# A change to a kernel

A Trainium2 kernel in Tile. Each change is traced through the code before it is run; then its result is given, and at the end why.

## The inputs

From the reference program:

~~~python
D_MODEL = 1024
BATCH = 1
SEQ = 1024
DEPTH = 1
GRID_W = 64
CTX_LEN = 256
HEAD_DIM = 64
ROPE_THETA = 10000.0
NORM_EPS = 1e-6
F32 = jnp.float32
A_HEADS = 4
A_QK = HEAD_DIM
A_V = 2 * HEAD_DIM
A_QBLOCK = 128
B_HEADS = 4
B_DK = HEAD_DIM // 2
B_DV = HEAD_DIM
B_GATE_RANK = 16
B_GATE_TAU = 16.0
B_CHUNK = 64
C_HEADS = 4
C_DH = HEAD_DIM
NA_ROWS = 8
NA_COLS = 16
A_WIDTH = A_HEADS * A_V
B_WIDTH = B_HEADS * B_DV
C_WIDTH = C_HEADS * C_DH
MIX_WIDTH = A_WIDTH + B_WIDTH + C_WIDTH
IN_SIZES = (A_HEADS * 2 * A_QK, A_HEADS * 2 * A_QK, A_WIDTH,
            B_HEADS * B_DK, B_HEADS * B_DK, B_WIDTH, B_WIDTH, 2 * B_GATE_RANK,
            C_WIDTH, C_WIDTH, C_WIDTH)
IN_WIDTH = sum(IN_SIZES)
N_GROUPS = 4
EXPERTS_PER_GROUP = 8
N_EXPERTS = N_GROUPS * EXPERTS_PER_GROUP
TOP_K = 2
EXPERT_HIDDEN = 512
MOE_BLOCK = 128
kernel_name = 'hybrid_prefix_diffusion_trunk'
_drawn_inputs = setup_inputs
def setup_inputs(seed: int = 0) -> dict:
    key = jax.random.key(seed)
    ks = jax.random.split(key, 23)
    D = D_MODEL
    def nrm(k, shape, s):
        return jax.random.normal(k, shape, F32) * s
    return {
        'x': nrm(ks[0], (BATCH, SEQ, D), 1.0),
        'c': nrm(ks[1], (BATCH, D), 1.0),
        'ctx': nrm(ks[2], (BATCH, CTX_LEN, D), 1.0),
        'c_ctx': nrm(ks[3], (D,), 1.0),
        'w_mod': nrm(ks[4], (DEPTH, D, 6 * D), 0.5 * D ** -0.5),
        'b_mod': nrm(ks[5], (DEPTH, 6 * D), 0.02),
        'norm1_g': 1.0 + nrm(ks[6], (DEPTH, D), 0.02),
        'norm2_g': 1.0 + nrm(ks[7], (DEPTH, D), 0.02),
        'w_in': nrm(ks[8], (DEPTH, D, IN_WIDTH), D ** -0.5),
        'w_out': nrm(ks[9], (DEPTH, MIX_WIDTH, D), MIX_WIDTH ** -0.5),
        'diff_lambda': nrm(ks[10], (DEPTH, 4, A_QK), 0.1),
        'diff_sub_g': 1.0 + nrm(ks[11], (DEPTH, A_V), 0.02),
        'gla_w_decay': nrm(ks[12], (DEPTH, 2, B_GATE_RANK, B_HEADS * B_DK), B_GATE_RANK ** -0.5),
        'gla_b_decay': nrm(ks[13], (DEPTH, 2, B_HEADS * B_DK), 0.1),
        'gla_norm_g': 1.0 + nrm(ks[14], (DEPTH, B_DV), 0.02),
        'na_rel_bias': nrm(ks[15], (DEPTH, C_HEADS, 2 * NA_ROWS - 1, 2 * NA_COLS - 1), 0.02),
        'w_router_group': nrm(ks[16], (DEPTH, D, N_GROUPS), D ** -0.5),
        'b_router_group': nrm(ks[17], (DEPTH, N_GROUPS), 0.01),
        'w_router_expert': nrm(ks[18], (DEPTH, D, N_EXPERTS), D ** -0.5),
        'b_router_expert': nrm(ks[19], (DEPTH, N_EXPERTS), 0.01),
        'w_expert_up': nrm(ks[20], (DEPTH, N_EXPERTS, D, 2 * EXPERT_HIDDEN), D ** -0.5),
        'w_expert_down': nrm(ks[21], (DEPTH, N_EXPERTS, EXPERT_HIDDEN, D), EXPERT_HIDDEN ** -0.5),
        'final_g': 1.0 + nrm(ks[22], (D,), 0.02),
    }
def setup_inputs(seed=0):
    import zlib
    import numpy as np
    out = dict(_drawn_inputs(seed))
    spreads = {}
    factors = {'norm1_g': 8.0,
     'norm2_g': 4.216,
     'diff_lambda': 3.938,
     'diff_sub_g': 29.65,
     'gla_w_decay': 2.784,
     'gla_b_decay': 7.327,
     'gla_norm_g': 8.0,
     'na_rel_bias': 184.585,
     'b_router_group': 21.416,
     'b_router_expert': 21.74,
     'final_g': 24.428}
    for name, (base, spread) in spreads.items():
        noise = np.random.default_rng([zlib.crc32(name.encode()), seed]).standard_normal(out[name].shape)
        drawn = base * np.exp(spread * noise) if base else spread * noise
        out[name] = jnp.asarray(drawn.astype(out[name].dtype))
    for name, factor in factors.items():
        out[name] = (out[name] * factor).astype(out[name].dtype)
    return out
~~~

## The kernel

This version passes the check below. Parts that the changes do not touch are left out, as marked.

~~~python
import numpy as np
from contextlib import ExitStack
import concourse.bass as bass
import concourse.tile as tile
from concourse import mybir
from concourse.bass import ds
F32 = mybir.dt.float32
F32R = mybir.dt.float32r
I32 = mybir.dt.int32
U32 = mybir.dt.uint32
AF = mybir.ActivationFunctionType
OP = mybir.AluOpType
AX = mybir.AxisListType
PSUM = bass.MemoryType.PSUM
DRAM = bass.MemoryType.DRAM
D = 1024
T = 1024
L = 256
TL = T + L
NT = 8
NTL = 10
EPS = 1e-6
E = 32
H = 512
CAP = 128
SP = 3
BP1, BET, BHT, BH2, BX1, BPEV = 2, 1, 1, 2, 2, 2
IH2 = 4
QENG = "avva"
ENG = "vvpvvppvapvapvvv"
W = [75.41, 40.8, 46.34, 55.14, 99.69, 109.74, 95.03]
RE = 7
RW = 34
# ... lines 34 to 46 stand in the diff
h.2.2 a.2.0 a.1.1 h.4.0 a.2.1 h.0.2 h.4.1 S.3.0 a.3.0 h.3.2 a.3.1 C.3 S.3.1 h.5.1 h.5.0 h.4.2 w a.4.1 S.3.4 h.6.1
# ... lines 48 to 54 stand in the diff
v.31 p3.6 place.4 router.5 nb.7 p2.6 norm2.6 ma.7 q1a.7 h0.6 h1.6 q0a.7 mb.7 q0b.7 table.4 q1b.7 choose.5 router.6
a0.7 h0.7 a1.7 rank.5 h1.7 norm2.7 choose.6 place.5 router.7 table.5 rank.6 place.6 H.7 choose.7 rank.7 table.6
place.7 table.7
"""
def body(nc, tc, d, tap=None, upto=None):
    tap = tap or {}
    ctx = ExitStack()
    def out_tap(name, ap):
        if name in tap:
            nc.sync.dma_start(tap[name], ap)
    def dmab(t, src):
        nc.sync.dma_start(t, src)
    G = ctx.enter_context(tc.tile_pool(name="G", bufs=1))
    DR = ctx.enter_context(tc.tile_pool(name="DR", bufs=1, space=DRAM))
    QS = DR.tile([4, 32, 8, T], F32, name="QS")
    KS = DR.tile([4, 32, 8, TL], F32, name="KS")
    VA = DR.tile([TL, 512], F32, name="VA")
    CQ = DR.tile([2, 128, T], F32, name="CQ")
    CK = DR.tile([2, 128, TL], F32, name="CK")
    VN = DR.tile([TL, 256], F32, name="VN")
    MR = DR.tile([2, 4, 512], F32, name="MR")
    H2 = DR.tile([T, D], F32, name="H2")
# ... lines 77 to 82 stand in the diff
        ri, vi = r.bitcast(I32), v.bitcast(I32)
        yield eng.tensor_scalar(ri, vi, -0.5, 1597463007.0, op0=OP.mult, op1=OP.add)
        for _ in range(3):
            yield eng.tensor_mul(t, r, r)
            if eng is nc.vector:
                yield eng.scalar_tensor_tensor(t, t, -0.5, v, op0=OP.mult, op1=OP.mult)
                yield eng.scalar_tensor_tensor(r, t, 1.5, r, op0=OP.add, op1=OP.mult)
            else:
                yield eng.tensor_mul(t, t, v)
                yield eng.tensor_scalar(t, t, -0.5, 1.5, op0=OP.mult, op1=OP.add)
                yield eng.tensor_mul(r, r, t)
    def eng(c):
        return {"v": nc.vector, "p": nc.gpsimd}[c]
    def copy(c, o, i):
        nc.scalar.copy(o, i) if c == "a" else eng(c).tensor_copy(o, i)
    def run(g):
        for _ in g:
            pass
    def rsqrt(v, r, t, eng=nc.vector):
        run(rsqrt_steps(v, r, t, eng))
    def bcast_rows(src_row_ap, n):
        return bass.AP(tensor=src_row_ap.tensor, offset=src_row_ap.offset, ap=[[0, 128], [1, n]])
# ... lines 105 to 109 left out
    wps = [None, WP.enter_context(tc.tile_pool(name="wa", bufs=1, side="right"))]
    BQ = ExitStack()
    bq = BQ.enter_context(tc.tile_pool(name="bq", bufs=1, side="right"))
    qbT = bq.tile([128, T], F32, name="qbT")
# ... lines 114 to 118 left out
    wps[0] = HP.enter_context(tc.tile_pool(name="wb", bufs=1))
# ... lines 120 to 123 left out
    def load_w(c0, later=False):
        wp = wps[turns.pop(0)]
        wh = wp.tile([128, 8, 256], F32R, name="wh")
        wl = wp.tile([128, 8, 256], F32R, name="wl")
        def parts():
            for z in range(2):
                s = slice(4 * z, 4 * z + 4)
# ... lines 131 to 133 left out
                nc.scalar.copy(wh[:, s], raw)
# ... lines 135 to 147 left out
    ps1 = P1.enter_context(tc.tile_pool(name="ps1", bufs=2, space=PSUM))
# ... lines 149 to 155 left out
    nc.scalar.activation(ce, cc, AF.Exp, scale=-1.0)
# ... lines 157 to 190 left out
        pr = ps1.tile([128, 512], F32, name="pt")
# ... lines 192 to 196 left out
    def mod_cols(i, a=None, row=None):
        pm = ps1.tile([128, 2, 2, 2], F32, name="pm", bufs=1)
        for m in range(2):
            for j in range(2):
                cs = slice(128 * j, 128 * j + 128)
# ... lines 202 to 230 left out
    def h_make(k, ci):
        t0, n = TCH[ci]
        s = 1 if ci == 2 else 0
        pt = ps1.tile([128, 512], F32, name="pt")
# ... lines 235 to 241 left out
    def qk_add(k, ci):
        t0, n = TCH[ci]
        ks = [int(x[0]) for x in pieces if int(x[1]) == ci]
# ... lines 245 to 253 left out
    rows, sums, wst = {}, {}, {}
# ... lines 255 to 287 left out
    for (c, ci), ps in pq.items():
# ... lines 289 to 315 left out
    st, late = {}, {}
    def proj_t(wh, wl, c, t0, n):
        ps = pj.tile([128, 512], F32, name="pj")
# ... lines 319 to 328 left out
        ps = pj.tile([128, 512], F32, name="pj")
# ... lines 330 to 358 left out
    def job_tok(dst, off):
        def f(wh, wl):
            for t in range(NTL):
                ps = yield from proj_k(wh, wl, t, 256)
                ev = st["p"].tile([128, 512], F32, name="e32")[:, :256]
# ... lines 364 to 381 left out
    def job_a(isq, p):
        def f(wh, wl):
            for t0, n in TCH[:2 if isq else 3]:
# ... lines 385 to 387 left out
                if t0 < T:
                    C_, S_ = st["cos"][:, t0:t0 + n], st["sin"][:, t0:t0 + n]
                    rs = []
                    for x, y, op in ((pa, pb, OP.subtract), (pb, pa, OP.add)):
                        t1 = st["p"].tile([128, 512], F32, name="t1")
                        t2 = st["p"].tile([128, 512], F32, name="t2")
# ... lines 394 to 401 left out
                for z, r in enumerate(rs):
# ... lines 403 to 411 left out
                    dst = QS if isq else KS
# ... lines 413 to 416 left out
    ST = ExitStack()
    def stage_a():
        ST.__exit__(None, None, None)
        ST2 = ST.enter_context(ExitStack())
        rp = ST2.enter_context(tc.tile_pool(name="rp", bufs=1))
        st["cos"] = rp.tile([128, T], F32, name="cosT")
# ... lines 423 to 430 left out
        w, job, before = nxt, job_rb, None
# ... lines 432 to 454 left out
        live = set(range(len(gens)))
# ... lines 456 to 466 left out
    mm = SM.enter_context(tc.tile_pool(name="mm", bufs=1))
    PB = ExitStack()
    pb = PB.enter_context(tc.tile_pool(name="pb", bufs=1, space=PSUM))
# ... lines 470 to 507 left out
        pt = pb.tile([128, 512], F32, name="pl", bufs=2)
        nc.tensor.transpose(pt[:32, :128], bmT, ident)
        rows = mm.tile([32, 128], F32, name="rows")
# ... lines 511 to 514 left out
    def gen_s():
        S1 = ExitStack()
        bs = S1.enter_context(tc.tile_pool(name="bs", bufs=1, side="right"))
# ... lines 518 to 550 left out
        bs = S2.enter_context(tc.tile_pool(name="bt", bufs=2, side="right"))
        grow = bs.tile([128, 256], F32, name="grow", bufs=1)
        dmab(grow, bass.AP(tensor=d["gla_g"].tensor, offset=d["gla_g"].offset, ap=[[0, 128], [0, 4], [1, 64]]))
# ... lines 554 to 594 left out
                cur = bs.tile([128, 64], F32, name="s0")
# ... lines 596 to 606 left out
        for n_, (z, (c0, c1, seq)) in enumerate(flat):
# ... lines 608 to 627 left out
    def gen_l():
# ... lines 629 to 641 left out
        def prep(g, lv, hm, n_):
# ... lines 643 to 645 left out
            if hm:
# ... lines 647 to 650 left out
                ev = eqt.rearrange("p (n u i) -> p n u i", u=2, i=hm)
# ... lines 652 to 682 left out
        def products(g, lv, hm, K, Q):
# ... lines 684 to 689 left out
            if hm <= 32:
                x_ = 1 if hm == 32 else 0
                pl = pb.tile([128, 512], F32, name="pl", bufs=2)[:, :GT * 128].rearrange("p (a b) -> p a b", b=32)
                for c in range(GT):
                    for j in range(4):
                        s0, t0 = c * 128 + 32 * j, c * 128 + 32 * (j ^ x_)
# ... lines 696 to 708 left out
            else:
                pl = pb.tile([128, 512], F32, name="pl", bufs=2).rearrange("p (a b) -> p a b", b=64)
                for c in range(GT):
                    for u in range(2):
                        s0, t0 = c * 128 + 64 * u, c * 128 + 64 * (1 - u)
# ... lines 714 to 757 left out
        def readout(g):
# ... lines 759 to 771 left out
            def turn(cg, c):
                pt = pb.tile([128, 512], F32, name="pl", bufs=2)
# ... lines 774 to 776 left out
            for c in range(GT):
                cg = g * GT + c
                o3 = oB[:, c, :].rearrange("p (a b) -> p a b", b=64)
# ... lines 780 to 792 left out
        for n_, (g, lv, hm) in enumerate(levels):
# ... lines 794 to 809 left out
    def gen_c():
# ... lines 811 to 863 left out
                s = c2.tile([128, 640], F32, name="cs", bufs=3)
# ... lines 865 to 876 left out
        def trans(hp_, w, j):
            s = prob[hp_, w][j]
            pt = pc.tile([128, 640], F32, name="cps")
# ... lines 880 to 900 left out
        for n_ in range(len(pairs) + 2):
# ... lines 902 to 916 left out
    def mrow(i):
        return bass.AP(tensor=mrf.tensor, offset=mrf.offset + i * D, ap=[[0, 128], [1, D]])
# ... lines 919 to 921 left out
    def wout_part(k, hi, lo, raw):
        wout_hi(k, hi, raw)
        wout_lo(k, hi, lo, raw)
    def wout_lo(k, hi, lo, raw):
        nc.vector.tensor_sub(lo[:, k, :], raw, hi[:, k, :].bitcast(F32))
    def wout_hi(k, hi, raw):
        nc.scalar.copy(hi[:, k, :], raw)
    def wout_early(row):
        hi = wps[1].tile([128, 8, 256], F32R, name="wh").rearrange("p (k a) f -> p k (a f)", k=2)
        lo = wps[1].tile([128, 8, 256], F32R, name="wl").rearrange("p (k a) f -> p k (a f)", k=2)
        for k in range(2):
# ... lines 933 to 937 left out
            eng(ENG[13]).tensor_mul(raw, raw, m2)
            wout_part(k, hi, lo, raw)
        return hi, lo
    def wout(row):
        o3 = late["o3"]
        hi = o3.tile([128, 2, D], F32R, name="whh")
        lo = o3.tile([128, 2, D], F32R, name="whl")
        for k in range(2):
            raw = o3.tile([128, D], F32, name="raw", bufs=2)
            dmab(raw, d["w_out"][row + 128 * k:row + 128 * k + 128, :])
            eng(ENG[14]).tensor_mul(raw, raw, late["m2"])
            wout_part(k, hi, lo, raw)
        return hi, lo
    def gen_o(rows_of, hi, lo, last=False):
        o1, x1 = late["o1"], late["x1"]
        for t in range(NT):
            mix = rows_of(t)
            mh = o1.tile([128, 2, 128], F32R, name="mh", bufs=2)
            ml = o1.tile([128, 2, 128], F32R, name="ml", bufs=2)
            nc.scalar.copy(mh, mix)
            eng(ENG[15]).tensor_sub(ml, mix, mh.bitcast(F32))
            for n in range(2):
                cs = slice(512 * n, 512 * n + 512)
                ps = pj.tile([128, 512], F32, name="pj")
                for k in range(2):
                    nc.tensor.matmul(ps, lhsT=mh[:, k, :], rhs=hi[:, k, cs], start=(k == 0), stop=False)
                    nc.tensor.matmul(ps, lhsT=mh[:, k, :], rhs=lo[:, k, cs], start=False, stop=False)
                    nc.tensor.matmul(ps, lhsT=ml[:, k, :], rhs=hi[:, k, cs], start=False, stop=(k == 1))
                nc.vector.tensor_add(x1[:, t, cs], ps, x1[:, t, cs])
                if last and n:
                    nc.scalar.dma_start(X1[t * 128:(t + 1) * 128, :], x1[:, t, :])
                yield 1.3
    Xp = tc.tile_pool(name="Xp", bufs=1)
    rws, early = [], []
    Rp = ExitStack()
    A = ExitStack()
    O1 = ExitStack()
    qtl = {}
    def load_q(t, g):
        q = qtl[t, g] = late["aq"].tile([128, 2, 4, 128], F32R, name="aq")
        for z in range(2):
            src = QS[2 * z:2 * z + 2].rearrange("z i q t -> (z i) q t")[:, 4 * g:4 * g + 4, t * 128:(t + 1) * 128]
            for half in range(2):
                dmab(q[64 * half:64 * half + 64, z].bitcast(F32), src)
    def last_steps():
        ST.__exit__(None, None, None)
        HP.__exit__(None, None, None)
        late["xp"] = xp = Xp.__enter__()
        late["tabs"] = (xp.tile([128, 192], F32, name="iot"), xp.tile([128, 2, NT], F32, name="gate"),
                        xp.tile([128, NT, 9], F32, name="gmx"), xp.tile([128, 2, NT], F32, name="eid"),
# ... lines 988 to 994 stand in the diff
        late["aq"] = A.enter_context(tc.tile_pool(name="aq", bufs=2))
        late["o1"] = o1 = O1.enter_context(tc.tile_pool(name="o1", bufs=1))
        late["x1"] = x1 = O1.enter_context(tc.tile_pool(name="x1", bufs=1)).tile([128, NT, D], F32, name="x1")
        for t in range(NT):
            dmab(x1[:, t, :], d["x"][t * 128:(t + 1) * 128, :])
    def load_a():
        aps = late["aps"]
        late["kk"] = kk = [aps[i // 2].tile([128, TL], F32R, name=f"ak{i}") for i in range(8)]
        late["va"] = va = [aps[h].tile([128, NTL, 128], F32, name=f"av{h}") for h in range(4)]
        vsrc = VA.rearrange("(t p) f -> p t f", p=128)
        load_q(0, 0)
        for h in range(4):
            for i in (2 * h, 2 * h + 1):
                dmab(kk[i].bitcast(F32), KS.rearrange("z i q t -> (z i) q t")[:, i, :])
            dmab(va[h], vsrc[:, :, 128 * h:128 * h + 128])
# ... lines 1010 to 1018 left out
    mixC = McS.__enter__().tile([128, 2, T], F32, name="mixC")
    CS = ExitStack()
    c2 = CS.enter_context(tc.tile_pool(name="c2", bufs=2, side="right"))
    pc = CS.enter_context(tc.tile_pool(name="pc", bufs=2, space=PSUM))
    merge((main, W[5]), (gen_c(), W[6]))
    out_tap("mixB", mixB.rearrange("p t j q -> p j t q"))
    out_tap("mixC", mixC)
    CS.__exit__(None, None, None)
    O3 = ExitStack()
    late["o3"] = O3.enter_context(tc.tile_pool(name="o3", bufs=1, side="right"))
# ... lines 1029 to 1038 left out
    if upto == "o1":
        nc.sync.dma_start(d["out"], X1)
# ... lines 1041 to 1044 left out
    xp, kk, va = late["xp"], late["kk"], late["va"]
    iot, gate, gmx, eid, rk, sidx, gidx, sido, gido, bexp, novt, lg, run_, acc, g01 = late["tabs"]
    dmab(iot, d["iota"])
    cio, cio99, cgrp = iot[:, 0:128], iot[:, 128:160], iot[:, 160:192]
    V = nc.vector
    a2 = A.enter_context(tc.tile_pool(name="a2", bufs=2))
# ... lines 1051 to 1053 left out
    rws.extend(Rp.enter_context(tc.tile_pool(name=f"rw{i}", bufs=1, side="right")) for i in range(RE))
# ... lines 1055 to 1062 left out
    dmab(lamv, bass.AP(tensor=dl.tensor, offset=dl.offset, ap=[[0, 128], [64, 4], [1, 64]]))
# ... lines 1064 to 1114 left out
    def ring():
        rws.append(rws.pop(0))
        return rws[-1].tile([128, D], F32, name="wraw")
# ... lines 1118 to 1136 left out
        nc.scalar.activation(p_, u.s[m], AF.Exp, bias=u.nm[:, m:m + 1], accum_out=accu)
    def a_mix(u):
        nm, (p0, p1) = u.nm, u.p
# ... lines 1140 to 1142 left out
    def a_trans(u, c0, nn):
        if c0 == 0:
            u.eT = a2.tile([128, TL], F32, name="eT", bufs=BET)
        pt = apt()
# ... lines 1147 to 1162 left out
    class Til:
# ... lines 1164 to 1167 left out
        def small(self, name, shape, bufs=2):
            return w2.tile([128] + shape, F32, name=name, bufs=bufs)
        def norm(self, a=0, b=4):
            ss = self.ss[:, :, a:b]
            v = self.small("nv", [4])[:, :b - a]
            r = self.small("nr", [2, 4])[:, :, :b - a]
            W = self.eng
            if W is V:
                yield V.scalar_tensor_tensor(v, ss[:, 1], EPS, ss[:, 1], op0=OP.mult, op1=OP.mult)
                yield V.scalar_tensor_tensor(v, ss[:, 0], 1.0 / 128, v, op0=OP.mult, op1=OP.add)
            else:
                yield W.tensor_mul(v, ss[:, 1], ss[:, 1])
                yield W.tensor_scalar(v, v, EPS, None, op0=OP.mult)
                yield W.tensor_scalar(r[:, 1], ss[:, 0], 1.0 / 128, None, op0=OP.mult)
                yield W.tensor_add(v, v, r[:, 1])
            yield from rsqrt_steps(v, r[:, 0], r[:, 1], W)
            for h in range(a, b):
                yield W.tensor_scalar(self.oA[:, h, :], self.oA[:, h, :], r[:, 0, h - a:h - a + 1], None, op0=OP.mult)
        def mixt(self, a=0, b=4):
# ... lines 1187 to 1189 left out
            pt = apt()
# ... lines 1191 to 1196 left out
            cs = slice(128 * a, 128 * b)
            nc.scalar.activation(self.m[:, cs], pt[:, cs], AF.Copy, scale=gsub)
            nc.scalar.copy(self.mh[:, cs], self.m[:, cs])
        def low(self, a=0, b=4, eng=nc.gpsimd):
            cs = slice(128 * a, 128 * b)
            eng.tensor_sub(self.ml[:, cs], self.m[:, cs], self.mh[:, cs].bitcast(F32))
        def proj_heads(self, ps, n, k0, k1):
            cs = slice(512 * n, 512 * n + 512)
# ... lines 1205 to 1209 left out
        def add_x1(self, ps, n):
# ... lines 1211 to 1213 left out
            cs = slice(512 * n, 512 * n + 512)
# ... lines 1215 to 1217 left out
        def proj(self, n, ps=None):
            ps = apt()[:, :256] if ps is None else ps
            cs = slice(256 * n, 256 * n + 256)
# ... lines 1221 to 1225 left out
            if self.t < NT - 2:
                ev = self.small("pev", [256], BPEV)
# ... lines 1228 to 1253 left out
        def late_h2(self):
            h2, x, r = self.h2, self.x1, self.r2[:, 0:1]
            rows = slice(self.t * 128, (self.t + 1) * 128)
# ... lines 1257 to 1265 left out
        def ht(self, g, pt=None, eng=None):
            if g == 0:
                self.hT = w2.tile([128, D], F32, name="hT", bufs=BHT).rearrange("p (a b) -> p a b", a=8)
            pt = apt() if pt is None else pt
# ... lines 1270 to 1331 left out
        def table(self, pt, out=None):
# ... lines 1333 to 1357 left out
    man.enter_context(tc.manual_schedule(engines={ET.PE, ET.DVE, ET.Activation}))
    t4, t5, t6, t7 = tl[4:]
    raws = {}
    for i in range(DRAIN):
# ... lines 1362 to 1378 left out
        if 8 <= i < 8 + RE:
            early.append(rws[i - 8].tile([128, D], F32, name="wraw"))
            e_, k_ = divmod(i - 8, 8)
# ... lines 1382 to 1415 left out
        if "rank" in todo:
            t_ = todo["rank"]
# ... lines 1418 to 1421 left out
        if "router" in todo:
            t_ = todo["router"]
# ... lines 1424 to 1438 left out
    def last_step(what, n):
        t_ = tl[min(n, NT - 1)]
        if what in ("s0", "s1"):
# ... lines 1442 to 1446 left out
        elif what in ("x0", "x1"):
# ... lines 1448 to 1450 left out
        elif what in ("T0", "T4"):
# ... lines 1452 to 1472 left out
        elif what in ("p0", "p1", "p2", "p3"):
# ... lines 1474 to 1480 left out
        elif what in ("a0", "a1"):
            t_.add_x1(St[0], int(what[1]))
        elif what in ("h0", "h1"):
# ... lines 1484 to 1488 left out
        elif what == "H":
            t_.late_h2()
        elif what == "rank":
            t_.rank(places[n])
        elif what == "place":
            run(t_.place())
        elif what == "table":
            t_.table(apt(), sidx if n == 7 else None)
    for x in LAST.split():
        what, n = x.split(".")
        last_step(what, int(n))
    def slot_rows(s_, g_):
        V.tensor_scalar(g_, s_, 1024 * 8 + T - 1, None, op0=OP.bitwise_and)
    V.tensor_scalar(g01, sidx[:, 0:2], T - 1, None, op0=OP.bitwise_and)
    slot_rows(sidx, gidx)
    ptot = apt()[:, :E]
# ... lines 1505 to 1508 left out
    if upto == "out":
        out_tap("lg", lg)
        out_tap("H2", H2)
    O2.__exit__(None, None, None)
    def overflow_tables(cid):
        def bc(ap2, n):
            return ap2[:, :, None].to_broadcast([128, NT, n])
        def rt_(name, shape, dt=F32, bufs=1):
            return e1.tile([128] + shape, dt, name=name, bufs=bufs)
        ge = rt_("ge", [NT, 4])
        V.tensor_tensor(ge, lg[:, :, 0:4], bc(gmx[:, :, 0], 4), op=OP.subtract)
# ... lines 1520 to 1523 left out
        V.tensor_reduce(pg, ge, axis=AX.X, op=OP.add)
# ... lines 1525 to 1532 left out
        ds_ = rt_("ds", [NT])
        V.tensor_scalar(ds_, dd, 1.0, None, op0=OP.add)
# ... lines 1535 to 1537 left out
        V.tensor_mul(gate[:, 0, :], ds_, pg)
# ... lines 1539 to 1541 left out
        V.tensor_mul(gate[:, 1, :], ds_, pg)
        yield
        ci32 = rt_("ci32", [E], I32)
        V.tensor_scalar(ci32, run_, 127.0, None, op0=OP.add)
        yield
        V.tensor_scalar(ci32, ci32, 7, None, op0=OP.arith_shift_right)
        yield
        ob = rt_("ob", [E])
        V.tensor_copy(ob, ci32)
        yield
        V.tensor_scalar(ob, ob, -1.0, 0.0, op0=OP.add, op1=OP.max)
        yield
        oin = rt_("oin", [E])
        one_ = rt_("one_", [E])
        nc.gpsimd.memset(one_, 1.0)
        yield
        V.tensor_tensor_scan(oin, one_, ob, 0.0, op0=OP.mult, op1=OP.add)
        yield
# ... lines 1560 to 1566 stand in the diff
                        op=OP.is_le)
        yield
        bs = e1.tile([1, NOV], F32, name="bs")
        V.tensor_reduce(bs, be, axis=AX.X, op=OP.add)
        yield
        V.tensor_scalar(bs, bs, float(E - 1), None, op0=OP.min)
        yield
        V.tensor_copy(bexp, bs)
        yield
        OH = rt_("OH", [NT, E])
        col = rt_("col", [2, NT])
        for j in range(2):
            V.tensor_tensor(OH, cio99[:, None, :].to_broadcast([128, NT, E]), bc(eid[:, j, :], E), op=OP.is_equal)
            yield
            V.tensor_tensor(OH, OH, oex[:, None, :].to_broadcast([128, NT, E]), op=OP.mult)
            yield
            V.tensor_reduce(col[:, j, :], OH, axis=AX.X, op=OP.add)
            yield
        ri = rt_("ri", [2, NT], I32)
        rq = rt_("rq", [2, NT])
        sl = rt_("sl", [2, NT])
        V.tensor_copy(ri, rk)
        yield
        V.tensor_scalar(ri, ri, 7, None, op0=OP.arith_shift_right)
# ... lines 1591 to 1593 left out
        V.scalar_tensor_tensor(sl, rq, -128.0, rk, op0=OP.mult, op1=OP.add)
# ... lines 1595 to 1597 left out
        V.tensor_scalar(rq, rq, 0.0, -999.0, op0=OP.is_equal, op1=OP.mult)
# ... lines 1599 to 1601 left out
        ptab = pe.tile([128, 4, 128], F32, name="ept")
        ptf = ptab.rearrange("p a b -> p (a b)")[:, :NOV]
        hot = {}
        for n_ in range(2 * NT + 2):
            if n_ > 1:
                m_ = n_ - 2
                nc.tensor.matmul(ptf, lhsT=hot[m_][0], rhs=hot[m_][1], start=(m_ == 0), stop=(m_ == 2 * NT - 1))
            if n_ < 2 * NT:
                j, t = divmod(n_, NT)
                hot[n_] = rt_("ohr", [128], bufs=3), rt_("ohc", [NOV], bufs=3)
                V.tensor_scalar(hot[n_][0], cio, sl[:, j, t:t + 1], None, op0=OP.is_equal)
                yield
                V.tensor_scalar(hot[n_][1], cio[:, :NOV], col[:, j, t:t + 1], cid[:, j, t:t + 1], op0=OP.is_equal, op1=OP.mult)
                yield
        V.tensor_scalar(sido, ptf, 8192.0, None, op0=OP.add)
        yield
        slot_rows(sido, gido)
    Ex = ExitStack()
    rws = [Ex.enter_context(tc.tile_pool(name=f"rw{i}", bufs=1)) for i in range(RE, RW)] + rws
    sp = Ex.enter_context(tc.tile_pool(name="sp", bufs=SP))
    e1 = Ex.enter_context(tc.tile_pool(name="e1", bufs=1))
    e2 = Ex.enter_context(tc.tile_pool(name="e2", bufs=2))
    pe = Ex.enter_context(tc.tile_pool(name="pe", bufs=2, space=PSUM))
    pd = Ex.enter_context(tc.tile_pool(name="pd", bufs=1, space=PSUM))
    m5 = e1.tile([128, D], F32, name="m5")
    xgs = [e1.tile([128, D], F32, name=f"xg{i}") for i in range(2)]
    gU, gU01, sU = gidx.bitcast(U32), g01.bitcast(U32), sidx.bitcast(U32)
    def e_load(src, n):
        out = []
        for kk in range(n):
            out.append(ring())
            nc.sync.dma_start(out[kk], src[:, kk, :])
        return out
    def split(raw):
        hi = sp.tile([128, D], F32R, name="whi")
        lo = sp.tile([128, D], F32R, name="wlo")
        nc.scalar.copy(hi, raw)
        nc.vector.tensor_sub(lo, raw, hi.bitcast(F32))
        return hi, lo
    def e_gather(gi_, xg):
        nc.gpsimd.indirect_dma_start(out=xg, out_offset=None, in_=H2,
                                     in_offset=bass.IndirectOffsetOnAxis(ap=gi_, axis=0),
                                     bounds_check=T - 1, oob_is_err=False)
    def x_tiles():
        return (e2.tile([128, 8, 128], F32R, name="xh", bufs=1), e2.tile([128, 8, 128], F32R, name="xl", bufs=1))
    def e_turn(src, n, h, l, g):
        pt = pe.tile([128, 4, 128], F32, name="ept")
        for i in range(4):
            nc.tensor.transpose(pt[:, i, :], src[:, (4 * g + i) * 128:(4 * g + i + 1) * 128], ident)
        gs = slice(4 * g, 4 * g + 4)
        nc.scalar.copy(h[:, gs, :], pt)
        nc.vector.tensor_sub(l[:, gs, :], pt, h[:, gs, :].bitcast(F32))
    def e_mm(ps, k, nk, w, a):
        hi, lo = w
        ah, al = a
        for n in range(2):
            cs = slice(512 * n, 512 * n + 512)
            nc.tensor.matmul(ps[:, cs], lhsT=ah[:, k, :], rhs=hi[:, cs], start=(k == 0), stop=False)
            nc.tensor.matmul(ps[:, cs], lhsT=ah[:, k, :], rhs=lo[:, cs], start=False, stop=False)
            nc.tensor.matmul(ps[:, cs], lhsT=al[:, k, :], rhs=hi[:, cs], start=False, stop=(k == nk - 1))
    def e_silu(pu):
        sg = e2.tile([128, 512], F32, name="sg", bufs=1)
        nc.scalar.activation(sg, pu[:, 0:512], AF.Sigmoid)
        nc.vector.tensor_mul(sg, sg, pu[:, 0:512])
        nc.vector.tensor_mul(sg, sg, pu[:, 512:])
        return sg
    def a_tiles():
        return (e2.tile([128, 4, 128], F32R, name="ah", bufs=1), e2.tile([128, 4, 128], F32R, name="al", bufs=1))
# ... lines 1670 to 1683 stand in the diff
        kind, e = blocks[b]
        if j < RE:
            loaded[j] = early[j]
        else:
            loaded[j] = ring()
# ... lines 1689 to 1707 stand in the diff
        for j in range(RW):
            load_tile(j)
# ... lines 1710 to 1723 stand in the diff
        e_turn(xgs[0], 8, *xs[0], 1)
        for j in range(1, SP):
            split_next(j)
        e_gather(gU[:, 2:3], xgs[0])
        nc.scalar.dma_start(m5, mrow(3))
        cid2 = e1.tile([128, 2, NT], F32, name="cid2")
# ... lines 1730 to 1745 stand in the diff
                ps = (pe.tile([128, D], F32, name="epu"), None)[0] if kind == 0 else pd.tile([128, D], F32, name="epy")
# ... lines 1747 to 1823 stand in the diff
    ctx.close()
LAM_INIT = 0.8 - 0.6 * 1.0
_SIZES = (512, 512, 512, 128, 128, 256, 256, 32, 256, 256, 256)
_OFF = [0]
for _s in _SIZES:
    _OFF.append(_OFF[-1] + _s)
def _columns():
    o = dict(zip(("qa", "ka", "va", "qb", "kb", "vb", "rb", "gb", "qn", "kn", "vn"), _OFF))
    r = np.arange
    def rot(base):
        out = []
        for p in range(2):
            for lo in (0, 16):
                for q in range(4):
                    b = base + (4 * p + q) * 64
                    out += [b + lo + r(16), b + 32 + lo + r(16)]
# ... lines 1840 to 1844 left out
    for _, c in parts:
        offs.append(n)
        n += len(c)
    return np.concatenate([c for _, c in parts]), tuple(offs)
PERM, OFFS = _columns()
def _constants():
    f4 = np.float32
    p = np.arange(128)
    c = {"ident": np.eye(128, dtype=f4)}
    inv = np.power(f4(10000.0), -(np.arange(16, dtype=f4) / f4(16))).astype(f4)
    t = np.arange(T)
    ang = np.concatenate([(t // 64).astype(f4)[:, None] * inv, (t % 64).astype(f4)[:, None] * inv], 1).T.astype(f4)
# ... lines 1857 to 1860 left out
    for hm in (1, 2, 4, 8, 16):
        r = p[:, None] % 32
        masks.append((r // (2 * hm) == q[None] // (2 * hm)) & (r // hm != q[None] // hm))
# ... lines 1864 to 1866 left out
    for w in range(8):
# ... lines 1868 to 1870 left out
        rs, cs = np.clip(r - 4, 0, 8), np.clip(q - 8, 0, 48)
        kr, kc = r0 + np.arange(12), c0 + np.arange(32)
        okr = (kr[None] >= rs[:, None]) & (kr[None] < rs[:, None] + 8)
        okc = (kc[None] >= cs[:, None]) & (kc[None] < cs[:, None] + 16)
# ... lines 1875 to 1877 left out
    c["iota"] = np.tile(np.concatenate([io, io[:E] - 99, io[:E] // 8 - 99]), (128, 1)).astype(f4)
# ... lines 1879 to 1881 left out
def prepare(x, c, ctx, c_ctx, w_mod, b_mod, norm1_g, norm2_g, w_in, w_out, diff_lambda, diff_sub_g, gla_w_decay,
            gla_b_decay, gla_norm_g, na_rel_bias, w_router_group, b_router_group, w_router_expert, b_router_expert,
            w_expert_up, w_expert_down, final_g):
# ... lines 1885 to 1929 left out
~~~

## The check

Each version is built for the chip and then run in the instruction-level simulator with its race detector on. The run must end, and the outputs must be finite and agree with the reference within bounds. A version can fail by a data race, a semaphore race, a deadlock, NaN or inf, wrong values, a read of memory that it has not written, or a refusal by the build. The simulator fills memory that was never written with NaN and refuses most reads of bytes that still belong to an earlier tile. Tile gives a tile its slot at its first write; tiles of one tag take their slots in the order in which the code first writes them, while other ready work may be reordered; a deadlock over slots is found when the kernel is built.

## Change 1, to the kernel above

~~~diff
--- before.py
+++ after.py
@@ -34,13 +34,13 @@
 NOV = 16
 TCH = [(0, 512), (512, 512), (1024, 256)]
 NSLOT = (E + NOV) * CAP
+HOLD = 2
 def stage_names():
     return ["mod", "proj", "b", "c", "a", "out", "route", "moe"]
 LAGS = dict(norm=1, mixt=3, p0=4, p1=5, p2=6, p3=7, norm2=7, ht0=8, ht1=9, router=10, rank=12, table=14)
 DRAIN = 30
 LATE = 3
 HL = 1
-XE = 4
 START = """
 Lx.0.4 Lm.0 Lx.4.8 R.0 Lm.1 Lw q.3 q.2 q.1 C.0 q.0 x.0.4 w q.5 q.6 q.7 q.4 h.0.0 x.4.8 a.0.0
 R.1 h.1.0 Lx.8.10 C.1 q.9 h.2.0 h.3.1 Lm.2 R.2 q.8 h.0.1 h.1.1 x.8.10 Lm.3 C.2 h.2.1 h.3.0 a.1.0 a.0.1 h.1.2
@@ -48,7 +48,7 @@
 S.3.2 a.4.0 h.6.0 a.5.0 h.7.0 a.4.2 a.1.2 h.7.1 a.2.2 a.6.0 a.7.0 h.6.2 h.5.2 a.6.1 h.7.2 S.3.3 S.3.6 S.3.5 a.3.2 a.7.1
 a.5.1 a.5.2 N a.7.2 a.6.2 S.3.7 a.0.2
 """
-FINAL = "t2 s0 s1 r01 o0 t3 o1 r23 t4 t5 o2 r45 t7 t6 o4 u5 r6 r7 o7 o3 o6"
+FINAL = "p0 p1 p2 a0 p3 a1 p4 a2 p5 n0 a3 p6 n2 a4 p7 o0 o1 a5 n4 o2 o3 a6 a7 o4 o5 N6 o6 o7"
 LAST = """
 s0.30 T0.28 table.3 m.29 s1.30 x1.30 T4.28 p2.5 T8.28 T0.29 x0.30 v.28 s0.31 T4.29 s1.31 m.30 x0.31 T8.29 router.4
 choose.4 p3.5 mixt.6 v.29 norm2.5 T0.30 T8.30 x1.31 m.31 T4.30 v.30 p0.6 na.7 rank.4 T0.31 T4.31 T8.31 h0.5 h1.5 p1.6
@@ -77,6 +77,7 @@
     X1 = DR.tile([T, D], F32, name="X1")
     YS = DR.tile([2 * T, D], F32, name="YS")
     TB = DR.tile([NSLOT, 1], I32, name="TB")
+    GTE = [DR.tile([T, 1], F32, name=f"GTE{i}") for i in range(HOLD)]
     ident = G.tile([128, 128], F32, name="ident")
     dmab(ident, d["ident"])
     def rsqrt_steps(v, r, t, eng):
@@ -988,7 +989,7 @@
                         xp.tile([128, 2, NT], F32, name="rk"), xp.tile([128, E], I32, name="sidx"),
                         xp.tile([128, E], I32, name="gidx"), xp.tile([128, NOV], I32, name="sido"),
                         xp.tile([128, NOV], I32, name="gido"), xp.tile([1, NOV], I32, name="bexp"),
-                        xp.tile([1, 1], I32, name="novt"), xp.tile([128, NT, 36], F32, name="lg"),
+                        xp.tile([1, 2], I32, name="novt"), xp.tile([128, NT, 36], F32, name="lg"),
                         xp.tile([128, E], F32, name="run"), xp.tile([128, E], F32, name="acc"),
                         xp.tile([128, 2], I32, name="g01"))
         late["aps"] = [A.enter_context(tc.tile_pool(name=f"ap{h}", bufs=1)) for h in range(4)]
@@ -1560,7 +1561,9 @@
         oex = rt_("oex", [E])
         V.tensor_sub(oex, oin, ob)
         yield
-        V.tensor_copy(novt, oin[0:1, E - 1:E])
+        V.tensor_copy(novt[:, 0:1], oin[0:1, E - 1:E])
+        yield
+        V.tensor_scalar(novt[:, 1:2], oin[0:1, E - 1:E], 1.0, None, op0=OP.min)
         yield
         be = e1.tile([1, NOV, E], F32, name="be")
         V.tensor_tensor(be, oin[0:1, None, :].to_broadcast([1, NOV, E]), cio[0:1, :NOV, None].to_broadcast([1, NOV, E]),
@@ -1670,14 +1673,19 @@
     def e_scatter(py, si_, last=False):
         y = e2.tile([128, D], F32, name="y", bufs=2)
         if last:
-            nc.vector.tensor_mul(y, py, m5)
+            nc.scalar.copy(y[:, 0:512], py[:, 0:512])
+            nc.vector.tensor_copy(y[:, 512:], py[:, 512:])
         else:
             nc.scalar.copy(y, py)
-            nc.gpsimd.tensor_mul(y, y, m5)
+        return y_scatter(y, si_)
+    def y_scatter(y, si_):
         return nc.gpsimd.indirect_dma_start(out=YS, out_offset=bass.IndirectOffsetOnAxis(ap=si_, axis=0),
                                             in_=y, in_offset=None, bounds_check=2 * T - 1, oob_is_err=False)
-    blocks = [x for e in range(E) for x in ((0, e), (1, e - 1)) if x[1] >= 0] + [(1, E - 1)]
+    ME = E - HOLD
+    blocks = [x for e in range(ME) for x in ((0, e), (1, e - 1)) if x[1] >= 0] + [(1, ME - 1)]
+    blocks += [(kind, e) for kind in range(2) for e in range(ME, E)]
     stream = [(b, k) for b, (kind, e) in enumerate(blocks) for k in range((8, 4)[kind])]
+    NM = 12 * ME
     loaded, pieces, xs, sgs, acts, scat = {}, {}, {}, {}, {}, []
     def load_tile(j):
         b, k = stream[j]
@@ -1689,19 +1697,91 @@
             src = (d["w_up"], d["w_down"])[kind][e, 128 * k:128 * k + 128, :]
             (nc.gpsimd if RW - LATE <= j < RW else nc.sync).dma_start(loaded[j], src)
     def split_next(j):
-        if j < len(stream):
+        if j < NM:
             pieces[j] = split(loaded.pop(j))
             if j + RW < len(stream):
                 load_tile(j + RW)
-    xts = []
-    def load_ends():
-        for t in range(XE):
-            load_x1(t, nc.gpsimd)
-    def load_x1(t, eng):
+            else:
+                fill()
+    def fill():
+        if wants:
+            wants.pop(0)()
+    xts, dgs, fgs = [], [], []
+    def kept():
         x2 = ring()
         rws.pop()
+        return x2
+    def load_x1(t, eng):
+        x2 = kept()
         eng.dma_start(x2, X1[t * 128:(t + 1) * 128, :])
         xts.append(x2)
+    def small(name, shape):
+        return e1.tile([128] + shape, F32, name=name)
+    gm = small("gm", [2, NT])
+    gs = small("gs", [HOLD])
+    Ph = []
+    def held_gates():
+        hold, few, held = small("hold", [2, NT]), small("few", [2, NT]), small("held", [HOLD, NT])
+        V.tensor_scalar(few, rk, float(CAP), None, op0=OP.is_lt)
+        yield
+        V.tensor_mul(few, few, gate)
+        yield
+        V.tensor_copy(gm, gate)
+        yield
+        nc.gpsimd.memset(gs, 0.0)
+        for i in range(HOLD):
+            V.tensor_scalar(hold, eid, float(ME + i - 99), None, op0=OP.is_equal)
+            yield
+            V.tensor_mul(hold, hold, few)
+            yield
+            V.tensor_sub(gm, gm, hold)
+            yield
+            V.tensor_add(held[:, i, :], hold[:, 0, :], hold[:, 1, :])
+            yield
+            nc.gpsimd.dma_start(GTE[i].rearrange("(t p) o -> p (t o)", p=128), held[:, i, :])
+        tk, tok = small("tk", [HOLD]), small("tok", [HOLD, NT])
+        V.tensor_copy(tk, gidx[:, ME:E])
+        yield
+        for i in range(HOLD):
+            V.tensor_scalar(tok[:, i, :], cio[:, :NT], -128.0, tk[:, i:i + 1], op0=OP.mult, op1=OP.add)
+            yield
+        for _ in range(12):
+            yield
+        for i in range(HOLD):
+            nc.gpsimd.indirect_dma_start(out=gs[:, i:i + 1], out_offset=None, in_=GTE[i],
+                                         in_offset=bass.IndirectOffsetOnAxis(ap=gU[:, ME + i:ME + i + 1], axis=0),
+                                         bounds_check=T - 1, oob_is_err=False)
+            yield
+        held_tok.append(tok)
+    def held_places(i):
+        Ph.append(kept().bitcast(F32R).rearrange("p (t q) -> p t q", t=NT))
+        for t in range(NT):
+            nc.gpsimd.tensor_scalar(Ph[i][:, t, :], cio, held_tok[0][:, i, t:t + 1], None, op0=OP.is_equal)
+    def load_y(t, j):
+        yts[t, j] = ring()
+        dmab(yts[t, j], YS[j * T + t * 128:j * T + (t + 1) * 128, :])
+    def load_fg():
+        fgs.append(kept())
+        dmab(fgs[0], bcast_rows(d["final_g"], D))
+    ygs = []
+    ywants = [lambda t=t, j=j: load_y(t, j) for t in range(NT) for j in range(2)]
+    wants = [lambda t=t: load_x1(t, nc.sync) for t in range(NT)] + [lambda i=i: held_places(i) for i in range(HOLD)]
+    wants += ywants + [lambda: ygs.append(kept()) for _ in range(2 * HOLD)] + [load_fg]
+    held_tok = []
+    def turn32(src, n, dst, g):
+        pt = pe.tile([128, 4, 128], F32, name="ept")
+        for i in range(4):
+            nc.tensor.transpose(pt[:, i, :], src[:, (4 * g + i) * 128:(4 * g + i + 1) * 128], ident)
+        (nc.vector.tensor_copy if g else nc.scalar.copy)(dst[:, 4 * g:4 * g + 4, :], pt)
+    def mm32(ps, k, nk, w, a):
+        for n in range(2):
+            cs = slice(512 * n, 512 * n + 512)
+            nc.tensor.matmul(ps[:, cs], lhsT=a[:, k, :], rhs=w[:, cs], start=(k == 0), stop=(k == nk - 1))
+    def scatter(i_):
+        for p_ in scat:
+            tc.declare_no_dep(i_.ins, p_.ins, reason="rows of other tokens or choices")
+        scat.append(i_)
+    yts = {}
     with tc.manual_schedule(engines={ET.PE, ET.DVE, ET.Activation, ET.Pool}):
         e_gather(gU01[:, 0:1], xgs[0])
         e_gather(gU01[:, 1:2], xgs[1])
@@ -1710,14 +1790,18 @@
         extra = {}
         for b, (kind, e) in enumerate(blocks):
             j0 = stream.index((b, 0))
-            if kind == 1:
-                before = j0 - 4 if e < E - 1 else j0 - HL
+            if kind == 1 and e < ME:
+                before = j0 - 4 if e < ME - 1 else j0 - 2
                 extra.setdefault(before, []).append(("h", e, 0))
-            if kind == 0 and e:
+            if kind == 0 and 0 < e < ME:
                 prev = max(i for i in range(b) if blocks[i][0] == 0)
                 jn = stream.index((prev + 1, 0)) if prev + 1 < b else j0
                 extra.setdefault(jn + (1 if jn < j0 else 0), []).append(("x", e, 0))
                 extra.setdefault(jn + (2 if jn < j0 else 0), []).append(("x", e, 1))
+            if kind == 0 and e >= ME:
+                jn = NM - (6, 2)[e - ME]
+                extra.setdefault(jn, []).append(("x", e, 0))
+                extra.setdefault(jn + 1, []).append(("x", e, 1))
         xs[0] = x_tiles()
         split_next(0)
         e_turn(xgs[0], 8, *xs[0], 0)
@@ -1730,16 +1814,21 @@
         nc.scalar.dma_start(cid2, d["dest"])
         side_work = iter(())
         ps = None
-        for j, (b, k) in enumerate(stream):
+        for j, (b, k) in enumerate(stream[:NM]):
             kind, e = blocks[b]
             for what, e_, g in extra.get(j, ()):
                 if what == "h":
                     acts[e_] = a_tiles()
                     e_turn(sgs.pop(e_), 4, *acts[e_], 0)
                 else:
-                    if g == 0:
-                        xs[e_] = x_tiles()
-                    e_turn(xgs[e_ % 2], 8, *xs[e_], g)
+                    if e_ >= ME:
+                        if e_ == ME and g == 0:
+                            xs[ME], xs[E - 1] = (a.bitcast(F32) for a in x_tiles())
+                        turn32(xgs[e_ % 2], 8, xs[e_], g)
+                    else:
+                        if g == 0:
+                            xs[e_] = x_tiles()
+                        e_turn(xgs[e_ % 2], 8, *xs[e_], g)
                     if g == 1 and e_ + 2 < E:
                         e_gather(gU[:, e_ + 2:e_ + 3], xgs[e_ % 2])
             if k == 0:
@@ -1747,77 +1836,142 @@
             e_mm(ps, k, (8, 4)[kind], pieces.pop(j), xs[e] if kind == 0 else acts[e])
             if (b, k) == (8, 0):
                 side_work = overflow_tables(cid2)
+            if (b, k) == (30, 0):
+                side_work = held_gates()
             next(side_work, None)
             if kind == 0 and k == 7:
                 sgs[e] = e_silu(ps)
             split_next(j + SP)
             if kind == 1 and k == 3:
-                i_ = e_scatter(ps, sU[:, e:e + 1], e == E - 1)
-                for p_ in scat:
-                    tc.declare_no_dep(i_.ins, p_.ins, reason="rows of other tokens or choices")
-                scat.append(i_)
-                if e == E - 3:
-                    load_ends()
+                scatter(e_scatter(ps, sU[:, e:e + 1], e == ME - 1))
+                if e == ME - 6:
+                    z_ = ring()
+                    nc.gpsimd.memset(z_, 0.0)
+                    for e_ in range(ME, E):
+                        scatter(y_scatter(z_, sU[:, e_:e_ + 1]))
         for _ in side_work:
             pass
-    for t in range(XE, NT):
-        load_x1(t, nc.sync)
-    fg = ring()
-    rws.pop()
-    dmab(fg, bcast_rows(d["final_g"], D))
-    nov = nc.values_load(novt[0:1, 0:1], min_val=0, max_val=NOV)
-    with tc.For_i(0, nov, 1) as i:
-        ev = nc.values_load(bexp[0:1, ds(i, 1)], engines=[mybir.EngineType.SP], min_val=0, max_val=E - 1)
-        gcol = e2.tile([128, 1], I32, name="gcol")
-        scol = e2.tile([128, 1], I32, name="scol")
-        nc.vector.tensor_copy(gcol, gido[:, ds(i, 1)])
-        nc.vector.tensor_copy(scol, sido[:, ds(i, 1)])
-        e_gather(gcol.bitcast(U32), xgs[0])
-        x, act = x_tiles(), a_tiles()
-        for g in range(2):
-            e_turn(xgs[0], 8, *x, g)
-        pu = pe.tile([128, D], F32, name="epu")
-        for k, w in enumerate(e_load(d["w_up"][ds(ev, 1)].rearrange("o (k p) f -> p (o k) f", p=128), 8)):
-            e_mm(pu, k, 8, split(w), x)
-        e_turn(e_silu(pu), 4, *act, 0)
-        py = pd.tile([128, D], F32, name="epy")
-        for k, w in enumerate(e_load(d["w_down"][ds(ev, 1)].rearrange("o (k p) f -> p (o k) f", p=128), 4)):
-            e_mm(py, k, 4, split(w), act)
-        e_scatter(py, scol.bitcast(U32))
-    if upto == "out":
-        for n_, t_ in (("gate", gate), ("sidx", sidx), ("gidx", gidx), ("sido", sido), ("gido", gido), ("novt", novt), ("bexp", bexp)):
-            out_tap(n_, t_)
-    yts = []
-    for t in range(NT):
-        yts.append((ring(), ring()))
-        for j in range(2):
-            dmab(yts[t][j], YS[j * T + t * 128:j * T + (t + 1) * 128, :])
-    s3 = e2.tile([128, NT], F32, name="s3", bufs=1)
-    r3 = e2.tile([128, 2, NT], F32, name="r3", bufs=1)
-    def f_step(what, ts):
-        t = ts[0]
-        xt, y0, y1 = xts[t], *yts[t]
-        a, b = ts[0], ts[-1] + 1
-        if what == "s":
-            nc.vector.scalar_tensor_tensor(xt, y0, gate[:, 0, t:t + 1], xt, op0=OP.mult, op1=OP.add)
-        elif what == "t":
-            nc.scalar.activation(y0, y0, AF.Copy, scale=gate[:, 0, t:t + 1])
-            nc.gpsimd.tensor_add(xt, xt, y0)
-        if what in "st":
-            nc.vector.scalar_tensor_tensor(xt, y1, gate[:, 1, t:t + 1], xt, op0=OP.mult, op1=OP.add)
+        s3 = small("s3", [NT])
+        r3 = small("r3", [2, NT])
+        pu, pys, a32, hl_ = {}, {}, {}, {}
+        def pre(t):
+            y0, y1 = yts[t, 0], yts[t, 1]
+            nc.scalar.activation(y0, y0, AF.Copy, scale=gm[:, 0, t:t + 1])
+            V.scalar_tensor_tensor(y0, y1, gm[:, 1, t:t + 1], y0, op0=OP.mult, op1=OP.add)
+            V.tensor_mul(y0, y0, m5)
+            V.tensor_add(xts[t], xts[t], y0)
+        def up(e, ks):
+            if ks[0] == 0:
+                pu[e] = pe.tile([128, D], F32, name="epu")
+            for k in ks:
+                mm32(pu[e], k, 8, loaded.pop(NM + 8 * (e - ME) + k), xs[e])
+                fill()
+        def hidden(e):
+            sgs[e] = e_silu(pu[e])
+        def turn_hidden(e):
+            if e == ME:
+                a32[ME], a32[E - 1] = (a.bitcast(F32) for a in a_tiles())
+            turn32(sgs[e], 4, a32[e], 0)
+        def down(e):
+            pys[e] = (pd.tile([128, D], F32, name="epy"), pe.tile([128, D], F32, name="epu"))[0] if e == ME else \
+                pe.tile([128, D], F32, name="epu")
+            for k in range(4):
+                mm32(pys[e], k, 4, loaded.pop(NM + 8 * HOLD + 4 * (e - ME) + k), a32[e])
+                fill()
+        def result(e):
+            i, py = e - ME, pys[e]
+            yg = ygs[i]
+            hi, lo = sp.tile([128, D], F32R, name="whi"), sp.tile([128, D], F32R, name="wlo")
+            hl_[e] = hi, lo
+            for n in range(2):
+                cs = slice(512 * n, 512 * n + 512)
+                V.scalar_tensor_tensor(yg[:, cs], py[:, cs], gs[:, i:i + 1], m5[:, cs], op0=OP.mult, op1=OP.mult)
+                nc.scalar.copy(hi[:, cs], yg[:, cs])
+                V.tensor_sub(lo[:, cs], yg[:, cs], hi[:, cs].bitcast(F32))
+            nc.scalar.copy(ygs[HOLD + i], py)
+        pss = {}
+        def place_held(n_, t):
+            ps = pss[t] = (pd.tile([128, D], F32, name="epy"), None)[0] if n_ % 3 == 1 else pe.tile([128, D], F32, name="epu")
+            for n in range(2):
+                cs = slice(512 * n, 512 * n + 512)
+                for m, (e, z) in enumerate((e, z) for e in range(ME, E) for z in range(2)):
+                    nc.tensor.matmul(ps[:, cs], lhsT=Ph[e - ME][:, t, :], rhs=hl_[e][z][:, cs], start=(m == 0),
+                                     stop=(m == 2 * HOLD - 1))
+        def add_held(t):
+            V.tensor_add(xts[t], pss[t], xts[t])
+            nc.scalar.activation(yts[t, 0], xts[t], AF.Square, accum_out=s3[:, t:t + 1])
+        def norm(a, b, eng_):
+            v = s3[:, a:b]
+            eng_.tensor_scalar(v, v, 1.0 / D, EPS, op0=OP.mult, op1=OP.add)
+            rsqrt(v, r3[:, 0, a:b], r3[:, 1, a:b], eng_)
+        def store(t):
+            V.scalar_tensor_tensor(xts[t], xts[t], r3[:, 0, t:t + 1], fgs[0], op0=OP.mult, op1=OP.mult)
+            nc.sync.dma_start(d["out"][t * 128:(t + 1) * 128, :], xts[t])
+        up(ME, range(8))
+        pre(0)
+        hidden(ME)
+        up(E - 1, range(2))
+        turn_hidden(ME)
+        up(E - 1, range(2, 8))
+        pre(1)
+        pre(2)
+        pre(3)
+        hidden(E - 1)
+        down(ME)
+        turn_hidden(E - 1)
+        pre(4)
+        result(ME)
+        down(E - 1)
+        pre(5)
+        pre(6)
+        pre(7)
+        result(E - 1)
+        for w in FINAL.split():
+            t = int(w[1])
+            if w[0] == "p":
+                place_held(t, t)
+            elif w[0] == "a":
+                add_held(t)
+            elif w[0] in "nN":
+                norm(t, t + 2, nc.gpsimd if w[0] == "n" else V)
+            else:
+                store(t)
+    again = nc.values_load(novt[0:1, 1:2], min_val=0, max_val=1)
+    with tc.For_i(0, again, 1):
+        for e in range(ME, E):
+            y_scatter(ygs[HOLD + e - ME], sU[:, e:e + 1])
+        nov = nc.values_load(novt[0:1, 0:1], min_val=0, max_val=NOV)
+        with tc.For_i(0, nov, 1) as i:
+            ev = nc.values_load(bexp[0:1, ds(i, 1)], engines=[mybir.EngineType.SP], min_val=0, max_val=E - 1)
+            gcol = e2.tile([128, 1], I32, name="gcol")
+            scol = e2.tile([128, 1], I32, name="scol")
+            nc.vector.tensor_copy(gcol, gido[:, ds(i, 1)])
+            nc.vector.tensor_copy(scol, sido[:, ds(i, 1)])
+            e_gather(gcol.bitcast(U32), xgs[0])
+            x, act = x_tiles(), a_tiles()
+            for g in range(2):
+                e_turn(xgs[0], 8, *x, g)
+            pu_ = pe.tile([128, D], F32, name="epu")
+            for k, w in enumerate(e_load(d["w_up"][ds(ev, 1)].rearrange("o (k p) f -> p (o k) f", p=128), 8)):
+                e_mm(pu_, k, 8, split(w), x)
+            e_turn(e_silu(pu_), 4, *act, 0)
+            py = pd.tile([128, D], F32, name="epy")
+            for k, w in enumerate(e_load(d["w_down"][ds(ev, 1)].rearrange("o (k p) f -> p (o k) f", p=128), 4)):
+                e_mm(py, k, 4, split(w), act)
+            e_scatter(py, scol.bitcast(U32))
+        for t in range(NT):
+            xt, y0, y1 = ring(), ring(), ring()
+            dmab(xt, X1[t * 128:(t + 1) * 128, :])
+            for j, y in enumerate((y0, y1)):
+                dmab(y, YS[j * T + t * 128:j * T + (t + 1) * 128, :])
+            V.tensor_scalar(y0, y0, gate[:, 0, t:t + 1], None, op0=OP.mult)
+            V.scalar_tensor_tensor(y0, y1, gate[:, 1, t:t + 1], y0, op0=OP.mult, op1=OP.add)
+            V.tensor_mul(y0, y0, m5)
+            V.tensor_add(xt, xt, y0)
             nc.scalar.activation(y0, xt, AF.Square, accum_out=s3[:, t:t + 1])
-        elif what == "r":
-            nc.vector.tensor_scalar(s3[:, a:b], s3[:, a:b], 1.0 / D, EPS, op0=OP.mult, op1=OP.add)
-            rsqrt(s3[:, a:b], r3[:, 0, a:b], r3[:, 1, a:b])
-        elif what == "o":
-            nc.vector.scalar_tensor_tensor(xt, xt, r3[:, 0, t:t + 1], fg, op0=OP.mult, op1=OP.mult)
-        elif what == "u":
-            nc.scalar.activation(xt, xt, AF.Copy, scale=r3[:, 0, t:t + 1])
-            nc.gpsimd.tensor_mul(xt, xt, fg)
-        if what in "ou":
+            norm(t, t + 1, V)
+            V.scalar_tensor_tensor(xt, xt, r3[:, 0, t:t + 1], fgs[0], op0=OP.mult, op1=OP.mult)
             nc.sync.dma_start(d["out"][t * 128:(t + 1) * 128, :], xt)
-    for w in FINAL.split():
-        f_step(w[0], [int(x) for x in w[1:]])
     Ex.__exit__(None, None, None)
     Rp.__exit__(None, None, None)
     Xp.__exit__(None, None, None)
~~~

### Trace

1. Hunks in order.
 - Constants: `HOLD = 2` added, `XE` gone, `FINAL` rewritten.
 - `GTE`: two DRAM tiles [1024,1].
 - `novt` becomes [1,2]; column 1 holds min(count,1).
 - `e_scatter` loses the `m5` product; `y_scatter` is split off.
 - `blocks`/`stream`: experts 30 and 31 go to the end; `NM = 12 * ME`.
 - `split_next`, `fill`, `kept`, `wants`: late use of the ring.
 - `held_gates`, `held_places`, `turn32`, `mm32`: new work (e1 tiles, tag `ept`).
 - `extra`: new places for "h" of expert 29 and "x" of experts 30 and 31.
 - Main loop: ends at NM; zero scatter at e = 24; `held_gates` from block 30.
 - Tail: `up`, `hidden`, `down`, `result`, `place_held`, `norm`, `store` (tags epu, epy, whi, wlo).
 - Loops: an outer `again` loop around the overflow loop, with a repeat of the ending.

2. Stream numbers. ME = 30 and NM = 360. Block (0,29) covers j = 344..351, (1,28) covers 352..355, (1,29) covers 356..359. The held blocks take 360..383. `split_next(j)` loads tile j+34 while j < 350; j = 350..359 call `fill()` ten times. `up` adds 16 and `down` 8, so 34 calls serve 8+2+16+4+1 = 31 wants. Every want is met.

3. Ring. Does `z_ = ring()` at e = 24 break the rotation? (1,24) ends at j = 307. `split_next(310)` has just loaded tile 344, so `z_` takes the slot of tile 311, still unsplit. The Pool memset waits for the split at j = 308, which needs nothing that Pool issues after the memset. Loads run one slot behind for a lap; tile 378 takes the slot of `z_`. By `split_next(350)` the next slot is again that of tile 350. Closed by that count.

4. Held gates. `overflow_tables` starts at block 8, j = 52; `held_gates` replaces it at block 30, j = 184, leaving 132 steps. The printed yields, with the omitted lines estimated, come to about 70, so nothing appears cut off. `held_gates` needs under 30 steps, ending near j = 213, before `held_places` reads `held_tok[0]` at `split_next(358)`. `gs` is zeroed on Pool before the gathers skip empty slots; an empty slot has index 8192, whose `tok` is at least 7296, so no place column matches. Closed.

5. Placement of the transposes. For e = 29, `before = j0 - 4 if e < ME - 1 else j0 - 2` gives 356 - 2 = 354. For e = 30, `jn = NM - (6, 2)[e - ME]` gives 354 for g = 0 and 355 for g = 1. For e = 31 it gives 358 and 359. Within an iteration the `extra` items come before `e_mm(ps, k, ...)`. Does each transpose find an `ept` slot, and each copy its destination?

6. Slots. `pe` has `bufs=2`, so `ept` has two slots. Tag `epu` has two slots of two banks, `epy` one of two: 2 + 4 + 2 = 8 banks, PSUM full. `a_tiles()` gives `ah` and `al` with `bufs=1`. The holder of `ah`/`al` is `acts[28]`, read by `e_mm` at j = 352, 353, 354 and 355, the last with k = 3.

7. Instructions in code order at 354 and 355:
 - j = 354, "h" 29: PE transposes into ept slot A. ScalarE `nc.scalar.copy(h[:, gs, :], pt)` is the first write of the new `ah`. VectorE then subtracts into the new `al`, reading slot A and `ah`.
 - j = 354, "x" 30 g = 0: PE transposes into ept slot B; `turn32` copies it with `nc.scalar.copy`.
 - j = 354: `e_mm` with `acts[28]`, k = 2.
 - j = 355, "x" 30 g = 1: a third `ept`, transposed by PE.
 - j = 355: `e_mm` with `acts[28]`, k = 3.

8. Waits. The new `ah` cannot be written until the old one is released, which is after `e_mm` at 355. So the ScalarE copy of slot A stands until then, and the VectorE subtraction behind it. The copy of slot B is the next of these on ScalarE, which follows the written order inside `tc.manual_schedule`, so slot B stays held too. The third `ept` needs A or B. Its transposes stand on PE ahead of `e_mm` at 355. The circle is: transposes of x 30 g = 1 → ept release → ScalarE copy into `ah` → release of `acts[28]` → `e_mm` at 355 → behind those transposes on PE.

9. Could PE pass the transposes? The loop is inside `tc.manual_schedule(engines={ET.PE, ET.DVE, ET.Activation, ET.Pool})`, so these engines follow the written order. On the chip, the Trainium skill's TensorE page lets only LDWEIGHTS be pulled ahead; MATMULs, which a PE transpose is, stay in program order. Could an older ept still be free as a third? No, the tag has two slots. Could `ah` be free sooner? The k = 3 read is in 355, and `(1,28)` has no other activation tile.

10. The version before is not caught: it put the last "h" at `j0 - HL`, that is j0 - 1, with one `ept` before the last `e_mm` and no "x" items around it. For other experts the "h" at j0 - 4 falls inside an up block, when the old `acts` is finished (e = 28: 348, with `acts[27]` last read at 343). So only the triple at 354/355 closes a circle.

11. The rest, briefly. `xh`/`xl` for the held experts: `xs[29]` is last read at 351, free by 354. In the tail, epu and epy reuse follows `FINAL`: p3 after a0, p4 after a1, p5 after a2, p6 after a3, p7 after a4; each needed release is written earlier. n0, n2, n4 and N6 follow their squares. The spare `pe.tile` in `down(ME)` is never written, so it takes no slot. `result` reads only one PSUM operand per VectorE instruction.

12. `pre` now reads YS before the overflow loop. Rows of tokens past CAP would still be unwritten if any expert overflowed. The average load is 2048/32 = 64 against 128; whether the drawn inputs overflow cannot be settled from the printed lines. This is a possible fault, later than step 8. e1 grows by some 400 bytes; the total cannot be formed.

13. Weighing. The circle of step 8 depends on no data, only on code order, two `ept` slots and one `ah` slot, and is met first, when the slots are assigned at build. The unwritten YS rows are only possible and come later. The forecast is a deadlock over slots, found when the kernel is built.

Verdict before the run: it deadlocks (chance of passing: 9 in 100).

### Result

The version deadlocked.

~~~text
DeadlockException: Deadlock detected!
Tile wraw_15305 (needed by I-15306, InstTensorScalarPtr from kernel.py::1759) is waiting for a slot of tag 'wraw' (without tag= or offset=, a tile's tag is its name) of pool 'rw19' (bufs=1); all of that tag's slots are held by wraw_14782.
Tile ah_15260 (needed by I-15267, InstTensorCopy from kernel.py::1655) is waiting for a slot of tag 'ah' (without tag= or offset=, a tile's tag is its name) of pool 'e2' (bufs=1); all of that tag's slots are held by ah_15174.
Tile ept_15289 (needed by I-15290, InstMatmult from kernel.py::1774) is waiting for a slot of tag 'ept' (without tag= or offset=, a tile's tag is its name) of pool 'pe' (bufs=2); all of that tag's slots are held by ept_15262, ept_15271.
Tile wraw_15287 (needed by I-15288, InstDMACopy from kernel.py::1716) is waiting for a slot of tag 'wraw' (without tag= or offset=, a tile's tag is its name) of pool 'rw18' (bufs=1); all of that tag's slots are held by wraw_14770.
Tile wraw_15511 (needed by I-15512, InstDMACopy from kernel.py::66) is waiting for a slot of tag 'wraw' (without tag= or offset=, a tile's tag is its name) of pool 'rw7' (bufs=1); all of that tag's slots are held by wraw_15118.
If the tiles on a line above must be live at the same time, raise bufs= for their tag or give some of them another tag.
  line 2080, in kernel: with tile.TileContext(nc) as tc:
~~~

## Trying a fix

Step 8 found this circle: ah_15260 waits for ah_15174, that is acts[28], while ept_15289 waits for ept_15262 and ept_15271, held at j = 354. The wraw lines follow from the halted splits, slot rotation and later loads. A repair must leave one ept slot recyclable before j = 355.

~~~diff
--- before.py
+++ after.py
@@ -1792,5 +1792,5 @@
             j0 = stream.index((b, 0))
             if kind == 1 and e < ME:
-                before = j0 - 4 if e < ME - 1 else j0 - 2
+                before = j0 - 4 if e < ME - 1 else j0 - 1
                 extra.setdefault(before, []).append(("h", e, 0))
             if kind == 0 and 0 < e < ME:
~~~

At 354 only x 30 g = 0 remains, and its copy into the free xh releases its ept slot. At 355 h 29 and x 30 g = 1 occupy two slots, so PE reaches the last e_mm of acts[28]. The tail's PSUM and ring order recounts clean. The e1 space total, the spare unwritten epu tile and possible unwritten YS rows remain unproved; together they are the main doubt. Chance of passing: 70 in 100.

The patched version passed the check.

The run confirms that the build no longer deadlocks and the check's outputs agree, with the patched version not run on a chip. It does not show whether any expert overflows on other inputs. The patch cures the fault and gives up only having the last `h` transposed ahead of the `e_mm` at 354. "A repair must leave one ept slot recyclable before j = 355" is too strong: setting x 30 g = 1 after the `e_mm` at 355 would also break the circle.

## Why change 1 failed

A tile takes its slot at its first write, and these engines follow the written order inside `tc.manual_schedule(...)`, a reading that rests on its name. So PE may have no more `ept` tiles to write before the read that frees `ah` than the two slots can carry while one copy waits for `ah`. Before the change `j0 - HL` put that copy's transposes directly before the last `e_mm`, with no `x` half between.

On a chip. The build stops while the instructions are being ordered, so no program exists and nothing reaches a chip.

The trace in hindsight. The forecast of a deadlock at build was right. Steps 7 and 8 decided it and hold.

Step 4 estimates the yields of `overflow_tables` across left-out lines, and step 9 reads the name `manual_schedule` for its ordering.

Step 12's doubt, `pre` reading YS rows past CAP before the overflow loop, stands unchanged in the patched version. The pass settles it for the check's inputs only. The step leaves out that, when the overflow count is not zero, the `again` loop runs the overflow blocks, reads X1 and YS afresh and stores every tile of the output again, so the doubt concerns the early read and not the final values. The tail of step 11, its unwritten `pe.tile` included, and the space in e1 also passed there.

To carry over. When a change moves transposes between the last reads of a single-slot tile in a manually ordered region, count the PSUM tiles PE must write before the read that frees that slot, and check which of them are drained by copies queued behind the waiting one.
